# A change to a kernel

A Trainium2 kernel in raw Bass. Each change is traced through the code before it is run; then its result is given, and at the end why.

## The inputs

From the reference program:

~~~python
D_MODEL = 1024
BATCH = 1
SEQ = 512
DEPTH = 1
N_HEADS = 8
HEAD_DIM = 64
V_DIM = 2 * HEAD_DIM
QK_WIDTH = N_HEADS * 2 * HEAD_DIM
ATTN_WIDTH = N_HEADS * V_DIM
Q_BLOCK = 128
SSM_WIDTH = D_MODEL // 2
SSM_GROUP = 16
SSM_GROUPS = SSM_WIDTH // SSM_GROUP
SSM_STATE = 64
DT_MIN = 1e-3
DT_MAX = 1e-1
D_FF = 4 * D_MODEL
N_BUCKETS = 32
MAX_DISTANCE = 128
EPS = 1e-6
IN_WIDTH = 2 * QK_WIDTH + ATTN_WIDTH + SSM_WIDTH + 2 * D_MODEL
SPLITS = [QK_WIDTH, 2 * QK_WIDTH, 2 * QK_WIDTH + ATTN_WIDTH,
          2 * QK_WIDTH + ATTN_WIDTH + SSM_WIDTH,
          2 * QK_WIDTH + ATTN_WIDTH + SSM_WIDTH + D_MODEL]
kernel_name = 'hybrid_diffattn_s5_gated_block'
~~~

The reference program's inputs, by name, type and shape:

~~~text
x: float32 [1, 512, 1024]
g_mix: float32 [1, 1024]
w_in: float32 [1, 1024, 5632]
lambda_q1: float32 [1, 64]
lambda_k1: float32 [1, 64]
lambda_q2: float32 [1, 64]
lambda_k2: float32 [1, 64]
subln_g: float32 [1, 128]
rel_bias: float32 [32, 8]
ssm_a_re: float32 [1, 32, 64]
ssm_a_im: float32 [1, 32, 64]
ssm_log_dt: float32 [1, 32]
ssm_b_re: float32 [1, 32, 64, 16]
ssm_b_im: float32 [1, 32, 64, 16]
ssm_c_re: float32 [1, 32, 16, 64]
ssm_c_im: float32 [1, 32, 16, 64]
ssm_d: float32 [1, 512]
w_glu: float32 [1, 512, 2048]
w_out: float32 [1, 1024, 1024]
g_mlp: float32 [1, 1024]
w1: float32 [1, 1024, 4096]
w2: float32 [1, 4096, 1024]
g_final: float32 [1024]
~~~

## The kernel

This version passes the check below. Parts that the changes do not touch are left out, as marked.

~~~python
import math
from contextlib import ExitStack
import numpy as np
import concourse.bass as bass
from concourse import mybir
from concourse.alu_op_type import AluOpType as ALU
ACT = mybir.ActivationFunctionType
F32 = mybir.dt.float32
F32R = mybir.dt.float32r
P = 128
SEQ, D_MODEL = 512, 1024
N_HEADS, HEAD_DIM, V_DIM = 8, 64, 128
SSM_WIDTH, SSM_GROUP, SSM_GROUPS, SSM_STATE = 512, 16, 32, 64
# ... lines 14 to 18 left out
TOK = SEQ // P
KT = D_MODEL // P
UT = SSM_WIDTH // P
PAIRS = SSM_GROUPS // 2
CHUNK = 8
# ... lines 24 to 30 stand in the diff
U_SSM, U_V, U_GA, U_QK, U_GS, U_GLU, U_OUT, U_MLP = 0, 4, 12, 20, 36, 44, 52, 60
U_BT, U_TAPS, U_DRIVE = 10, 13, 15
CHUNKS_FF, UPS, TILES = 4, 8, 4
# ... lines 34 to 41 left out
B_SCORE, B_WT, B_O, B_QK, B_GATE, B_Y, B_S, B_T = 0, 2, 3, 4, 5, 7, 4, 4
# ... lines 43 to 50 left out
def build(nc, x, g_mix, w_in, lambda_q1, lambda_k1, lambda_q2, lambda_k2, subln_g, rel_bias,
# ... lines 52 to 55 left out
    at = {"next": base}
    def sb(name, shape, dt=F32, offset=None):
        size = 4 * int(np.prod(shape[1:]))
        if offset is None:
            offset = at["next"]
            at["next"] += (size + 31) // 32 * 32
        at[name] = offset
        return nc.alloc_sbuf_tensor_at(name, list(shape), dt, offset=offset)
    def sem(name):
        return ctx.enter_context(nc.semaphore(name))
    ident = sb("ident", [P, P])
    hT_hi = sb("hT_hi", [P, KT, SEQ], F32R)
    hT_lo = sb("hT_lo", [P, KT, SEQ], F32R)
    raw = sb("raw", [P, RING, 1024])
    w_hi = sb("w_hi", [P, RING, 1024], F32R)
    w_lo = sb("w_lo", [P, RING, 1024], F32R)
    mixA = sb("mixA", [P, TOK, D_MODEL])
    V = sb("V", [P, TOK, D_MODEL])
    u_sb = sb("u_sb", [P, TOK, SSM_WIDTH])
# ... lines 75 to 78 left out
    S = sb("S", [P, 2, PAIRS, CHUNKS])
# ... lines 80 to 90 left out
    cols = sb("cols", [P, 2 * KT + UT])
# ... lines 92 to 95 left out
    rstd = sb("rstd", [P, 3, TOK])
# ... lines 97 to 110 left out
    c_nat = sb("c_nat", [P, 2, UT, 2, SSM_STATE], offset=pt + 12288)
    c_pk = sb("c_pk", [P, 2, PAIRS, SSM_GROUP], offset=pt + 16384)
    oneh = sb("oneh", [N_BUCKETS, BIAS_W], offset=pt + 18432)
    frow = sb("frow", [N_HEADS, BIAS_W], offset=pt + 20992)
    cols_nat = sb("cols_nat", [2 * KT + UT, P], offset=pt + 23552)
    E_re = sb("E_re", [P, PAIRS, CHUNKS], offset=pt)
# ... lines 117 to 123 stand in the diff
    BL = sb("BL", [P, PAIRS, 2, CHUNK, SSM_GROUP], offset=at["mixA"])
    bt = sb("bt", [P, 4, PAIRS, SSM_GROUP], offset=at["S"])
    Bb = sb("Bb", [P, 2, PAIRS, SSM_GROUP], offset=at["S"] + 4096)
    turned_powers = sb("turned_powers", [P, CHUNK, 2, PAIRS], offset=at["S"] + 6144)
    bl_t = sb("bl_t", [P, 2, PAIRS, CHUNK, SSM_GROUP], offset=at["CL"])
    cl_t = sb("cl_t", [P, PAIRS, CHUNK + 1, SSM_GROUP], offset=at["u_sb"])
# ... lines 130 to 132 left out
    taps = sb("taps", [P, UT, TAPS * SSM_GROUP], offset=at["S"])
    toep = sb("toep", [P, SSM_GROUPS, P], offset=at["BT"])
    u_pairs = sb("u_pairs", [P, PAIRS, CHUNK, SSM_GROUP], offset=at["u_sb"])
    y_rows = sb("y_rows", [P, TOK, PAIRS, 2, SSM_GROUP], offset=at["u_sb"])
    em = sb("em", [P, 2, PAIRS, CHUNKS // 2], offset=pt + 16384)
    rt = sb("rt", [P, 4, PAIRS * CHUNKS], offset=at["CL"])
    CLx = sb("CLx", [P, 2, PAIRS, CHUNK * SSM_GROUP], offset=at["u_sb"])
# ... lines 140 to 142 left out
    yg = sb("yg", [P, UT, SEQ], offset=at["CL"])
    mixS = sb("mixS", [P, TOK, D_MODEL], offset=at["V"])
    gT_hi = sb("gT_hi", [P, UT, SEQ], F32R, offset=at["q_hi"])
    gT_lo = sb("gT_lo", [P, UT, SEQ], F32R, offset=at["bias"])
# ... lines 147 to 155 left out
    ones = sb("ones", [P, P], offset=at["mixA"] + 28672 + 2048)
# ... lines 157 to 162 left out
    ps = ctx.enter_context(nc.psum_tensor("ps", [P, 8, 512], F32))
    g1_col, g2_col, d_col = cols[:, 0:KT], cols[:, KT:2 * KT], cols[:, 2 * KT:2 * KT + UT]
    u_dram = nc.dram_tensor("u_dram", [SEQ, SSM_WIDTH], F32, kind="Internal").ap()
    y_dram = nc.dram_tensor("y_dram", [SEQ, SSM_WIDTH], F32, kind="Internal").ap()
    taps_dram = nc.dram_tensor("taps_dram", [SSM_WIDTH, TAPS * SSM_GROUP], F32, kind="Internal").ap()
    frow_dram = nc.dram_tensor("frow_dram", [N_HEADS, SKEW, BIAS_W], F32, kind="Internal").ap()
    x_in = [sem(f"x_in{t}") for t in range(TOK)]; cols_in = sem("cols_in"); x_again = sem("x_again")
# ... lines 170 to 175 left out
    frow_out = sem("frow_out"); frow_done = sem("frow_done"); frow_mm = sem("frow_mm")
    bias_in = [sem(f"bias_in{i}") for i in range(2)]
    raw_in = [sem(f"raw_in{i}") for i in range(RING)]
# ... lines 179 to 185 stand in the diff
    gates_done = sem("gates_done"); zt_used = sem("zt_used")
    cols_turned = sem("cols_turned"); cols_copied = sem("cols_copied")
    prep = sem("prep"); lam_dots = sem("lam_dots"); args_ready = sem("args_ready")
# ... lines 189 to 289 left out
        bank, c0 = ((B_SCORE + m, 0), (5, 256 * m), (B_SCORE + m, P), (6 + m, 0))[i]
# ... lines 291 to 301 left out
    def turn_y_bank(k):
        return (5, 6, 7, 4)[k]
# ... lines 304 to 310 stand in the diff
        else:
# ... lines 312 to 324 stand in the diff
        def load_bias(h):
            if h >= 2:
                sp.wait_ge(score_read, 2 * TOK * (h - 1))
            else:
                sp.wait_ge(taps_mm, 1)
                sp.wait_ge(frow_done, 16)
# ... lines 331 to 338 stand in the diff
            sp.dma_start(dst, src).then_inc(prm_in, 16)
        for src, dst in ((bass.AP(subln_g.tensor, 0, [[0, P], [1, V_DIM]]), gsub[:, :]),
# ... lines 341 to 351 left out
            sp.dma_start(dst, src).then_inc(consts_in, 16)
        def load_u():
            sp.wait_ge(u_stored, 16)
            for g2 in range(2):
                src = bass.AP(u_dram.tensor, 256 * g2, [[CHUNK * SSM_WIDTH, CHUNKS], [SSM_WIDTH, CHUNK], [1, 256]])
                dst = u_nat[64 * g2:64 * g2 + 64, :, :, :].rearrange("p t i h -> p t (i h)")
                sp.dma_start(dst, src).then_inc(u_loaded, 16)
        def store_taps():
            sp.wait_ge(taps_set, 2 * UT)
# ... lines 361 to 378 left out
        def move_y():
            sp.wait_ge(y_copied, UT)
            for g2 in range(2):
                dst = bass.AP(y_dram.tensor, 256 * g2, [[CHUNK * SSM_WIDTH, CHUNKS], [SSM_WIDTH, CHUNK], [1, 256]])
                src = y_sb[64 * g2:64 * g2 + 64, :, :, :].rearrange("p t i h -> p t (i h)")
                sp.dma_start(dst, src).then_inc(y_stored, 16)
# ... lines 385 to 387 left out
        for u in range(RING, U_MLP):
# ... lines 389 to 408 left out
            if u == U_OUT:
                sp.wait_ge(y_mm, UT)
# ... lines 411 to 416 left out
        for c in range(CHUNKS_FF):
            for n in range(UPS):
                if c == 0 and n < RING:
                    sp.wait_ge(w_lo_done, U_MLP + n - RING + 1)
                elif c == 0:
                    sp.wait_ge(y_turned, UT)
                else:
                    sp.wait_ge(t4_sum, 16 * c)
                    sp.wait_ge(w_lo_done, product_unit(c - 1, (2, 4, 5, 6)[n // 2], n % 2) + 1)
                load_block(n, up_source(c, n))
            if c:
                sp.wait_ge(w_lo_done, product_unit(c - 1, 3, 1) + 1)
            for i in range(2):
                sp.dma_start(T1_w[:, i, :].rearrange("p (k n) -> p k n", k=2), down_source(c, i)).then_inc(t1_in, 16)
            for m in range(UPS):
                sp.wait_ge(w_lo_done, up_unit(c, m) + 1)
# ... lines 433 to 447 left out
    N_PRM, N_CONST, N_COLS = 3, 13, 3
# ... lines 449 to 452 left out
    def half_cols(t, which):
        h = last_half(t) if which else 1 - last_half(t)
        return slice(512 * h, 512 * h + 512)
    @block.gpsimd
    def _(pool):
        nc.gpsimd.memset(ident[:, :], 0.0).then_inc(ident_set, 1)
        nc.gpsimd.memset(eps_t[:, :], EPS).then_inc(tiles_set, 1)
        nc.gpsimd.memset(halfpi[:, :], math.pi / 2).then_inc(tiles_set, 1)
        pool.wait_ge(ident_set, 1)
        nc.gpsimd.affine_select(out=ident[:, :], in_=ident[:, :], compare_op=ALU.not_equal, fill=1.0,
# ... lines 463 to 473 stand in the diff
        nc.gpsimd.memset(taps[:, :, 0:TAPS * SSM_GROUP - P], 0.0).then_inc(spread_set, 1)
        pool.wait_ge(y_loaded, 16)
# ... lines 476 to 478 left out
        for c in range(CHUNKS_FF):
# ... lines 480 to 488 left out
            pool.wait_ge(w_lo_done, product_unit(c, 0, 1) + 1)
# ... lines 490 to 493 left out
            pool.wait_ge(w_lo_done, product_unit(c, 1, 1) + 1)
# ... lines 495 to 510 left out
    def _(act):
        def col(src):
            return src.rearrange("(k p) -> k p", p=P)
        act.wait_ge(tiles_set, 2)
        nc.scalar.activation(osq[:, 0:1], eps_t[:, :], ACT.Sqrt)
# ... lines 516 to 531 stand in the diff
            act.wait_ge(raw_in[u % RING], 16 * (u // RING + 1))
            if u >= RING:
                act.wait_ge(unit_used, u - RING + 1)
            nc.scalar.activation(w_hi[:, u % RING, :], raw[:, u % RING, :], ACT.Identity).then_inc(w_hi_done, 1)
        def turn_hi(g, k, gain):
# ... lines 537 to 550 stand in the diff
                act.wait_ge(args_ready, 1)
                nc.scalar.activation(prm[:, 4, :], prm[:, 2, :], ACT.Exp).then_inc(prep_act, 1)
                act.wait_ge(lam_dots, 2)
                nc.scalar.activation(nlam[:, 2:4], nlam[:, 0:2], ACT.Exp).then_inc(prep_act, 1)
            if u == 2:
                act.wait_ge(args_ready, 3)
# ... lines 557 to 562 stand in the diff
            else:
                act.wait_ge(unit_used, U_V)
            nc.scalar.activation(u_sb[:, t, :].rearrange("p (g i h) -> p i g h", g=2, i=PAIRS),
                                 ps[:, B_S + t, :].rearrange("p (i g h) -> p i g h", g=2, i=PAIRS),
                                 ACT.Identity).then_inc(u_copied, 1)
        act.wait_ge(u_copied, TOK)
        act.dma_start(u_dram.rearrange("(t p) n -> p t n", p=P), u_sb[:, :, :]).then_inc(u_stored, 16)
        def pair_u():
            act.wait_ge(u_loaded, 32)
            nc.scalar.activation(u_pairs[:, :, :, :], u_nat[:, :, :, :].rearrange("p t i h -> p i t h"),
                                 ACT.Identity).then_inc(u_paired, 1)
        def copy_c():
            for ri in range(2):
                act.wait_ge(c_turned, ri + 1)
                for g2 in range(2):
                    rows = slice(64 * g2, 64 * g2 + 64)
                    src = ps[rows, 4 + ri, :].rearrange("p (t j g h) -> p (t j) g h", t=UT, g=2, h=SSM_GROUP)
                    nc.scalar.activation(c_pk[rows, ri, :, :], src[:, :, g2, :], ACT.Identity).then_inc(c_packed, 1)
        def copy_ut():
            for n in range(UT):
                act.wait_ge(ut_turned, n + 1)
                nc.scalar.activation(UTc[:, 4 * n:4 * n + 4, :].rearrange("p i c -> p (i c)"),
                                     ps[:, ut_bank(n), :], ACT.Identity).then_inc(ut_copied, 1)
        def keep_cl():
            act.wait_ge(CL_done, 2)
            for g2 in range(2):
                rows = slice(64 * g2, 64 * g2 + 64)
                nc.scalar.activation(CLx[rows, g2, :, :], CL[rows, g2, :, 1:CHUNK + 1, :].rearrange("p i t h -> p i (t h)"),
                                     ACT.Identity).then_inc(CL_kept, 1)
        def copy_bt(ri):
            for n in range(UT):
                act.wait_ge(bt_turned, UT * ri + n + 1)
                nc.scalar.activation(BT[:, 4 * n:4 * n + 4, ri, :],
                                     ps[:, B_S + n, :].rearrange("p (i s) -> p i s", i=4),
                                     ACT.Identity).then_inc(bt_copied, 1)
        for u in range(U_V, U_QK):
# ... lines 599 to 613 left out
            if last:
                for t in range(TOK):
                    wait_rows(act, c, t)
                    if c < 2:
                        nc.scalar.activation(V[:, t, 512 * c:512 * c + 512], ps[:, t, :],
                                             ACT.Identity).then_inc(nat_copied, 1)
                    else:
                        if c == 2:
                            act.wait_ge(bt_turned, 2 * UT)
                        nc.scalar.activation(mixA[:, t, 512 * (c - 2):512 * (c - 1)], ps[:, t, :], ACT.Tanh,
                                             scale=0.5).then_inc(nat_copied, 1)
        def copy_qk(v):
# ... lines 626 to 632 left out
            dst = (q_hi, k_hi)[v % 2][:, h % 2, :]
            nc.scalar.activation(dst, ps[:, qk_bank(v), :], ACT.Identity,
                                 scale=(HEAD_DIM ** -0.5 if v % 2 == 0 else 1.0)).then_inc(qk_copied, 1)
# ... lines 636 to 642 left out
        def copy_wT(n):
# ... lines 644 to 649 left out
            nc.scalar.activation(wT[:, n % 2, 0:L], ps[:, turned_bank(n), c0:c0 + L], ACT.Identity).then_inc(wT_copied, 1)
        def copy_y(b):
            act.wait_ge(y_mm, b + 1)
            nc.scalar.activation(y_sb[:, :, 4 * b:4 * b + 4, :].rearrange("p t i h -> p i t h"),
                                 ps[:, B_Y, :].rearrange("p (i t h) -> p i t h", i=4, t=CHUNK),
                                 ACT.Identity).then_inc(y_copied, 1)
        def square_o(h):
            act.wait_ge(pv_done, TOK * (h + 1))
            for i in range(TOK):
# ... lines 659 to 661 left out
                nc.scalar.activation(osq[:, :], ps[:, B_O, P * i:P * i + P], ACT.Square,
                                     scale=rinv[:, n % 8, 0:1],
                                     accum_out=ssq[:, i, h:h + 1]).then_inc(o_squared, 1)
        def gate_tanh(c, t):
            wait_rows(act, c, t)
            nc.scalar.activation(mixS[:, t, 512 * (c - 4):512 * (c - 3)], ps[:, gate_bank(c, t), :], ACT.Tanh,
                                 scale=0.5).then_inc(nat_copied, 1)
# ... lines 669 to 704 left out
        nc.scalar.activation(ssq[:, :, :], ssq[:, :, :], ACT.Sqrt, bias=eps_t[:, :],
                             scale=1.0 / V_DIM).then_inc(rsub_step, 1)
        for u in range(U_GS + 4, U_GLU):
            split_hi(u + 2)
            if u == U_GS + 4:
# ... lines 710 to 713 left out
                for k in range(UT):
                    act.wait_ge(gelu_done, k + 1)
                    nc.scalar.activation(gT_hi[:, k, :], yg[:, k, :], ACT.Identity).then_inc(gT_hi_done, 1)
        for t in range(TOK):
            gate_tanh(5, t)
        for u in range(U_GLU, U_OUT):
# ... lines 720 to 724 left out
            if (u - U_GLU) % 4 == 1:
                for t in range(TOK):
# ... lines 727 to 730 left out
                    nc.scalar.activation(zt[:, n % 2, :], ps[:, t, :], ACT.Tanh, scale=0.5).then_inc(nat_copied, 1)
# ... lines 732 to 752 left out
        def step_hi(g, src):
            act.wait_ge(unit_used, U_MLP + g - RING + 1)
            nc.scalar.activation(w_hi[:, g % RING, :], src, ACT.Identity).then_inc(w_hi_done, 1)
# ... lines 756 to 771 left out
        def f_hi(c, n):
# ... lines 773 to 778 left out
            nc.scalar.activation(out, src, ACT.Identity).then_inc(f_hi_done, 1)
        def sums_hi(c, q):
            act.wait_ge(f_sum, 4 * (TILES * c + q + 1))
            nc.scalar.activation(fa_hi[:, S1:S4 + 1, q, :], fsum[:, :, :], ACT.Identity).then_inc(f_hi_done, 1)
# ... lines 783 to 785 left out
        nc.scalar.activation(ms[:, 1, 1, :], ms[:, 1, 1, :], ACT.Sqrt, bias=eps_t[:, :],
                             scale=1.0 / D_MODEL).then_inc(x_rt, 1)
        up_hi(0, 3)
        act.wait_ge(rstd_spread, 1)
        nc.scalar.activation(rows_rstd[:, :], ps[:, 2, :], ACT.Identity).then_inc(rows_rstd_set, 1)
        def scale_out(t):
            act.wait_ge(x_rstd, TOK + t + 1)
            act.wait_ge(gained, t + 1)
            nc.scalar.activation(x2[:, t, half_cols(t, 0)], x2[:, t, half_cols(t, 0)], ACT.Identity,
                                 scale=rstd[:, 2, t:t + 1]).then_inc(out_ready, 1)
        def last_stats(t):
# ... lines 797 to 799 left out
            act.wait_ge(x_rt, TOK + 2)
            nc.scalar.activation(ms[:, 2, 1, t:t + 1], ms[:, 2, 1, t:t + 1], ACT.Sqrt,
                                 bias=ms[:, 2, 0, t:t + 1], scale=1.0 / D_MODEL).then_inc(x_rt, 1)
        for c in range(CHUNKS_FF):
# ... lines 804 to 816 left out
            for j in range(PRODUCTS):
# ... lines 818 to 829 left out
                if c == LAST_FF and j == 2:
                    act.wait_ge(f_lo_done, 3 * TILES * CHUNKS_FF)
                    for t in range(2):
                        product_done(act, c, 0, t)
                        nc.scalar.activation(whole[:, t, :], ps[:, t, :], ACT.Identity).then_inc(whole_set, 1)
# ... lines 835 to 838 left out
                if c == LAST_FF and j == 5:
# ... lines 840 to 843 left out
                    nc.scalar.activation(ms[:, 2, 0, :], ms[:, 2, 0, :], ACT.Identity, bias=eps_t[:, :],
                                         scale=1.0 / D_MODEL).then_inc(x_rt, 1)
# ... lines 846 to 850 left out
        act.wait_ge(x_rstd, TOK + 3)
        act.wait_ge(row2_gained, 1)
        nc.scalar.activation(x2[:, 2, half_cols(2, 1)], row2_gain[:, :], ACT.Identity,
                             scale=rstd[:, 2, 2:3]).then_inc(row2_ready, 1)
        last_stats(3)
        act.wait_ge(x_rstd, 2 * TOK)
        act.wait_ge(gained, TOK)
        for c0, done in ((512, row3_middle), (768, row3_sides)):
            part = x2[:, TOK - 1, c0:c0 + 256]
            nc.scalar.activation(part, part, ACT.Identity, scale=rstd[:, 2, TOK - 1:TOK]).then_inc(done, 1)
    @block.vector
    def _(dve):
# ... lines 863 to 865 left out
            ins.then_inc(prep, 1)
        def settle():
# ... lines 868 to 874 stand in the diff
            else:
# ... lines 876 to 896 stand in the diff
        def split_lo(n=1):
            for _ in range(n):
                u = lo_next[0]
                lo_next[0] += 1
                if u == U_V:
                    dve.wait_ge(w_lo_done, U_V)
                dve.wait_ge(w_hi_done, u + 1)
                TT(w_lo[:, u % RING, :], raw[:, u % RING, :], w_hi[:, u % RING, :].bitcast(F32),
                   ALU.subtract).then_inc(w_lo_done, 1)
# ... lines 906 to 931 left out
        link(STT(out=prow(RED), in0=prow(TURNS), scalar=-C1, in1=prow(TH), op0=ALU.mult, op1=ALU.add))
        settle()
        link(STT(out=prow(RED), in0=prow(TURNS), scalar=-C2, in1=prow(RED), op0=ALU.mult, op1=ALU.add))
        settle()
        link(STT(out=prow(RED), in0=prow(TURNS), scalar=-C3, in1=prow(RED), op0=ALU.mult, op1=ALU.add))
        settle()
        TS(prow(RED), prow(RED), 3.1415925, -3.1415925, ALU.min, ALU.max).then_inc(args_ready, 1)
        dve.wait_ge(args_ready, 2)
        STT(out=prow(ABS), in0=prow(RED), scalar=-1.0, in1=prow(RED), op0=ALU.mult,
            op1=ALU.max).then_inc(args_ready, 1)
# ... lines 942 to 973 left out
        TS(frow[:, 0:512], ps[0:N_HEADS, 5, :], 1.0, None, ALU.mult).then_inc(frow_out, 1)
        TS(frow[:, 512:BIAS_W], ps[0:N_HEADS, 6, 0:BIAS_W - 512], 0.0, MASKED, ALU.mult, ALU.add).then_inc(frow_out, 1)
# ... lines 976 to 987 left out
        TT(Bb[:, 0, :, :], bt[:, 0, :, :], bt[:, 1, :, :], ALU.subtract).then_inc(bb_done, 1)
# ... lines 989 to 1011 left out
        dve.wait_ge(turned, KT)
# ... lines 1013 to 1021 left out
        TT(BL[:, :, 0, :, :], BL[:, :, 0, :, :], bl_t[:, 0, :, :, :], ALU.subtract).then_inc(BL_done, 1)
# ... lines 1023 to 1028 left out
        for ri in range(2):
            for g2 in range(2):
                rows, cols = slice(64 * g2, 64 * g2 + 64), slice(16 * g2, 16 * g2 + 16)
                TS(bbd[rows, ri, :, cols], Bb[rows, ri, :, :], 1.0, None, ALU.mult).then_inc(bb_spread, 1)
        split_lo()
        dve.wait_ge(c_packed, 4)
        dve.wait_ge(ut_turned, UT)
# ... lines 1036 to 1050 left out
        STT(out=CL[:, 1, :, :, :], in0=CL[:, 1, :, :, :], scalar=-1.0, in1=cl_t[:, :, :, :],
            op0=ALU.mult, op1=ALU.subtract).then_inc(CL_done, 2)
# ... lines 1053 to 1115 left out
        for k, (src, e) in enumerate(((in_re, er), (in_im, ei), (in_im, er), (in_re, ei))):
# ... lines 1117 to 1229 left out
        for half in range(2):
            cols = slice(512 * half, 512 * half + 512)
# ... lines 1232 to 1264 left out
        def add_chunk(c, index):
            for t in range(TOK):
                wait_rows(dve, c, t)
                cols = slice(512 * (c % 2), 512 * (c % 2) + 512)
# ... lines 1269 to 1315 left out
        def plus(c, j, t, row, side, before):
            product_done(dve, c, j, t)
            dve.wait_ge(plus_done, max(0, before))
            cols = slice(512 * side, 512 * side + 512)
# ... lines 1320 to 1343 left out
        def join_p6():
# ... lines 1345 to 1348 left out
            for t in range(2):
                dve.wait_ge(p6_joined, t + 1)
                dve.wait_ge(plus_done, PLUS * (LAST_FF - 1) + 7 + t)
                TT(x2[:, t, 512:1024], x2[:, t, 512:1024], whole[:, t, :], ALU.subtract).then_inc(c12_joined, 1)
        def join_p7():
# ... lines 1354 to 1357 left out
            for t in range(2):
                dve.wait_ge(p7_joined, t + 1)
                dve.wait_ge(plus_done, PLUS * (LAST_FF - 1) + 4 + 2 * t)
                TT(x2[:, 2 + t, 512:1024], x2[:, 2 + t, 512:1024], whole[:, t, :], ALU.subtract).then_inc(c22_joined, 1)
        def row_rstd(t):
            dve.wait_ge(x_rt, TOK + 2 + t + 1)
            nc.vector.reciprocal(rstd[:, 2, t:t + 1], ms[:, 2, 1, t:t + 1]).then_inc(x_rstd, 1)
            dve.wait_ge(x_rstd, TOK + t + 1)
        def finish_half(t):
            dve.wait_ge(plus_done, PLUS * LAST_FF + 7 + t)
            cols = half_cols(t, 1)
# ... lines 1369 to 1374 left out
        dve.wait_ge(turned, 2 * KT)
        nc.vector.memset(ones[:, :], 1.0).then_inc(diag_set, 1)
        dve.wait_ge(x_rt, TOK + 1)
        nc.vector.reciprocal(rstd2[:, :], ms[:, 1, 1, :]).then_inc(scale_ready, 1)
        dve.wait_ge(scale_ready, 1)
        for t in range(TOK):
            TS(diag[:, t, :], ident[:, :], rstd2[:, t:t + 1], None, ALU.mult).then_inc(diag_set, 1)
# ... lines 1382 to 1450 left out
        TS(x2[:, 2, half_cols(2, 0)], x2[:, 2, half_cols(2, 0)], rstd[:, 2, 2:3], None, ALU.mult).then_inc(row2_ready, 1)
# ... lines 1452 to 1458 left out
    def _(pe):
        def mm3(dst, a_hi, a_lo, b_hi, b_lo, start, stop):
            nc.tensor.matmul(dst, a_hi, b_hi, start=start, stop=False)
            nc.tensor.matmul(dst, a_hi, b_lo, start=False, stop=False)
            return nc.tensor.matmul(dst, a_lo, b_hi, start=False, stop=stop)
        def col_mm(u, bank, ks):
            for k in ks:
                c = slice(P * k, P * k + P)
                mm = mm3(ps[:, bank, :], w_hi[:, u % RING, c], w_lo[:, u % RING, c],
                         hT_hi[:, k, :], hT_lo[:, k, :], k == 0, k == KT - 1)
            return mm
        def row_unit_mm(u, c, r, n_rows, hi, lo, ready, per_row, tiles=range(TOK)):
            if 0 in tiles:
                pe.wait_ge(w_lo_done, u + 1)
            for t in tiles:
                if r == 0:
                    nat_free(c, t)
                for k2 in range(2):
                    k = 2 * r + k2
                    if t == 0 and ready is not None:
                        pe.wait_ge(ready, per_row + k + 1)
                    wc = slice(512 * k2, 512 * k2 + 512)
                    tc_ = slice(P * t, P * t + P)
                    mm = mm3(ps[:, t, :], hi[:, k, tc_], lo[:, k, tc_], w_hi[:, u % RING, wc],
                             w_lo[:, u % RING, wc], r == 0 and k2 == 0, r == n_rows - 1 and k2 == 1)
                if r == n_rows - 1 and t < TOK - 1:
                    mm.then_inc(nat_ready, 1)
            if TOK - 1 in tiles:
                unit_done(mm)
        def unit_done(mm):
            mm.then_inc(unit_used, 1)
        COPIED = {0: 0, 1: 1, 2: 2, 3: 3, 4: 4, 5: 5, 6: 6, 8: 7}
# ... lines 1491 to 1497 stand in the diff
                    pe.wait_ge(wT_copied, TOK * (N_HEADS - 1))
                elif t == 1:
# ... lines 1500 to 1502 left out
            elif c == 5:
                if t < B_WT:
                    pe.wait_ge(score_read, 2 * BLOCKS)
                elif t == B_WT:
# ... lines 1507 to 1509 left out
            elif c - 1 in COPIED:
                pe.wait_ge(nat_copied, TOK * COPIED[c - 1] + t + 1)
            else:
                pe.wait_ge(nat_added, TOK * ADDED[c - 1] + t + 1)
        def turn(g, ks, src, ready, count):
# ... lines 1515 to 1574 stand in the diff
            for n, row in enumerate((4, 5, 6, 15, 16)):
                mm = nc.tensor.transpose(ps[:, 4, PAIRS * n:PAIRS * n + PAIRS], prm[:, row, :],
                                         ident[0:PAIRS, 0:PAIRS])
# ... lines 1578 to 1584 left out
        def turn_c():
            for ri in range(2):
# ... lines 1587 to 1590 left out
                for ut in range(UT):
                    mm = nc.tensor.transpose(ps[:, 4 + ri, P * ut:P * ut + P],
                                             c_nat[:, ri, ut, :, :].rearrange("p a s -> p (a s)"), ident[:, :])
                mm.then_inc(c_turned, 1)
        def turn_u():
            pe.wait_ge(u_paired, 1)
            for n in range(UT):
# ... lines 1598 to 1607 left out
        def turn_bl(ri):
            pe.wait_ge(BL_done, ri + 1)
            for n in range(UT):
                if ri:
                    pe.wait_ge(bt_copied, n + 1)
                else:
                    pe.wait_ge(ut_copied, UT)
# ... lines 1615 to 1618 left out
        def kernel_taps():
            pe.wait_ge(bb_spread, 4)
            pe.wait_ge(CL_done, 2)
            pe.wait_ge(bt_copied, UT + 1)
# ... lines 1623 to 1629 left out
        def drive():
            pe.wait_ge(bt_copied, 2 * UT)
# ... lines 1632 to 1657 left out
        def turn_y():
            pe.wait_ge(y_ordered, TOK)
            pe.wait_ge(y_copied, UT)
# ... lines 1661 to 1686 left out
        def qk_part(v, ks):
            u = U_QK + v
            if ks[0] == 0:
                pe.wait_ge(w_lo_done, u + 1)
# ... lines 1691 to 1753 left out
        def gate_tile(t):
            nat_free(4, t)
            for r in range(4):
                u = U_GS + r
                pe.wait_ge(w_lo_done, u + 1)
                for k2 in range(2):
                    k = 2 * r + k2
                    tc_, wc = slice(P * t, P * t + P), slice(512 * k2, 512 * k2 + 512)
# ... lines 1762 to 1767 left out
        for h in range(N_HEADS - 1):
# ... lines 1769 to 1783 left out
            if h < UT:
# ... lines 1785 to 1794 left out
        row_unit_mm(U_GS + 4, 5, 0, 4, hT_hi, hT_lo, None, 0, range(0, 1))
        pv(BLOCKS - 1)
        row_unit_mm(U_GS + 4, 5, 0, 4, hT_hi, hT_lo, None, 0, range(1, 2))
        turn_y()
        for u in range(U_GS + 4, U_GLU):
            row_unit_mm(u, 5, u - U_GS - 4, 4, hT_hi, hT_lo, None, 0, range(2, TOK) if u == U_GS + 4 else range(TOK))
        for u in range(U_GLU, U_OUT):
            n = u - U_GLU
            row_unit_mm(u, 6 + n // 2, n % 2, 2, gT_hi, gT_lo, gT_lo_done, 0)
            if n == 5:
                turn(1, range(0, 4), mixA, mixed_done, 16)
# ... lines 1806 to 1816 stand in the diff
            pe.wait_ge(diag_set, 1 + TOK)
            for t in range(TOK):
                mm = nc.tensor.matmul(ps[:, 2, P * t:P * t + P], ones[:, :], diag[:, t, :], start=True, stop=True)
            mm.then_inc(rstd_spread, 1)
        def up(c, n):
# ... lines 1822 to 1828 stand in the diff
                pe.wait_ge(plus_done, PLUS * (c - 1) + 9 + n)
            else:
                pe.wait_ge(f_relu, UPS * c + n - 1)
            for k in range(KT):
                w = slice(P * k, P * k + P)
# ... lines 1834 to 1848 stand in the diff
        def product(c, j):
            op = ORDER[j]
            if j:
                pe.wait_ge(f_lo_done, 3 * TILES * c + (11 if j == 1 else 12))
            for t in range(2):
                bank, rows = product_bank(c, j, t), slice(P * t, P * t + P)
                if c == 0 and j in (0, 2, 4):
                    if j == 0:
                        pe.wait_ge(f_relu, 3 + t)
# ... lines 1858 to 1864 stand in the diff
                    pe.wait_ge(plus_done, PLUS * c + 1 + t)
                elif j == 5 and c < LAST_FF:
                    pe.wait_ge(plus_done, PLUS * c + 4 + 2 * t)
                elif j == 5:
                    pe.wait_ge(p1_joined, t + 1)
                    pe.wait_ge(whole_set, t + 1)
                elif j == 6 and c < LAST_FF:
                    pe.wait_ge(plus_done, PLUS * c + 7 + t)
                elif j == 6:
                    pe.wait_ge(p6_joined, t + 1)
                for i in range(2):
                    u = product_unit(c, j, i)
                    if t == 0:
                        pe.wait_ge(w_lo_done, u + 1)
                    for k2 in range(2):
                        q, w = 2 * i + k2, slice(512 * k2, 512 * k2 + 512)
# ... lines 1881 to 1884 left out
                        mm = mm3(ps[:, bank, :], fa_hi[:, op, q, rows], fa_lo[:, op, q, rows],
                                 w_hi[:, u % RING, w], w_lo[:, u % RING, w], begins, ends and q == TILES - 1)
# ... lines 1887 to 1916 left out
~~~

## The check

Each version is built for the chip and then run in the instruction-level simulator with its race detector on. The run must end, and the outputs must be finite and agree with the reference within bounds. A version can fail by a data race, a semaphore race, a deadlock, NaN or inf, wrong values, a read of memory that it has not written, or a refusal by the build. The simulator fills memory that was never written with NaN and refuses most reads of bytes that still belong to an earlier tile. The race detector takes semaphore waits and drains, with what follows from them, as order. Queue order serves between TensorE's matmuls and transposes, except in the row-tile case below; on another engine it does not order a compute instruction's write after an earlier compute instruction's read, whatever the distance. It also counts as data races, when nothing orders them, two engines on one PSUM bank and 32-partition quadrant, reads included; two matmuls from different row tiles of one tiling mode into one bank and quadrant; and two Pool instructions in which different Q7 cores both read or both write the same 16 partitions, the cores being counted from each operand's start partition. A wait on an engine's compute instruction covers its earlier compute instructions. Most reads of SBUF or PSUM bytes last written under another tensor's name are refused, padding included.

## Change 1, to the kernel above

~~~diff
--- before.py
+++ after.py
@@ -24,7 +24,6 @@
 CHUNKS = SEQ // CHUNK
 TAPS = 2 * CHUNK - 1
 BIAS_W = 640
-FIRST_LO = 512
 SKEW = 32
 BLOCKS = N_HEADS * TOK
 RING = 4
@@ -117,7 +116,6 @@
     E_im = sb("E_im", [P, PAIRS, CHUNKS], offset=pt + 4096)
     bbd = sb("bbd", [P, 2, PAIRS, 32], offset=pt + 8192)
     decay = sb("decay", [P, PAIRS, CHUNKS], offset=pt + 12288)
-    x_diag = sb("x_diag", [P, P], offset=at["u_sb"])
     lamv = sb("lamv", [P, 2, 2, HEAD_DIM], offset=at["BT"])
     rb = sb("rb", [N_BUCKETS, N_HEADS], offset=at["BT"] + 1024)
     dtt = sb("dtt", [PAIRS, 2, 2], offset=at["BT"] + 1088)
@@ -179,7 +177,7 @@
     w_hi_done = sem("w_hi_done"); w_lo_done = sem("w_lo_done"); unit_used = sem("unit_used")
     ident_set = sem("ident_set"); tiles_set = sem("tiles_set")
     x_squared = sem("x_squared"); x_sq = sem("x_sq"); ms_sum = sem("ms_sum")
-    scale_ready = sem("scale_ready"); x_rt = sem("x_rt"); x_rstd = sem("x_rstd"); x_scaled = sem("x_scaled"); first_lo = sem("first_lo")
+    scale_ready = sem("scale_ready"); x_rt = sem("x_rt"); x_rstd = sem("x_rstd"); x_scaled = sem("x_scaled")
     turned = sem("turned"); hT_hi_done = sem("hT_hi_done"); hT_lo_done = sem("hT_lo_done")
     u_ready = sem("u_ready"); u_copied = sem("u_copied")
     nat_ready = sem("nat_ready"); nat_copied = sem("nat_copied"); nat_added = sem("nat_added")
@@ -304,7 +302,14 @@
     def turn_bank(g, k):
         if g == 2 and k >= 4:
             return k - 4
-        return (B_T + k) % 8 if g == 0 else B_T + k % 4
+        return B_T + k % 4
+    B_COLS, B_FREE = 7, 6
+    def x_turned(p, k):
+        return ps[:, k % 4, 256 * (k // 4):256 * (k // 4) + 256]
+    def pair_cols(p):
+        return slice(256 * p, 256 * p + 256)
+    def h_count(g, k):
+        return KT * (g + 1) + k + 1 if g else k + 1
     def wait_rows(eng, c, t):
         if t < TOK - 1:
             eng.wait_ge(nat_ready, (TOK - 1) * c + t + 1)
@@ -312,13 +317,11 @@
             eng.wait_ge(unit_used, last_unit(c) + 1)
     @block.sync
     def _(sp):
-        for t in range(TOK):
+        def load_x(t):
             sp.dma_start(mixA[:, t, :], x[0, P * t:P * t + P, :]).then_inc(x_in[t], 16)
         def load_raw(u):
             if u >= RING:
                 sp.wait_ge(w_lo_done, u - RING + 1)
-            if u == RING:
-                sp.wait_ge(first_lo, 1)
             dst = raw[:, u % RING, :]
             src = unit_source(u)
             sp.dma_start(dst.rearrange("p (k n) -> p k n", k=src.shape[1]), src).then_inc(raw_in[u % RING], 16)
@@ -331,8 +334,11 @@
             for p0 in range(0, P, SKEW):
                 src = bass.AP(frow_dram.tensor, h * SKEW * BIAS_W + P - 1 - p0, [[BIAS_W - 1, SKEW], [1, SEQ]])
                 sp.dma_start(bias[p0:p0 + SKEW, h % 2, :], src).then_inc(bias_in[h % 2], 16)
-        for u in range(RING):
-            load_raw(u)
+        for p in range(2):
+            load_x(2 * p)
+            load_x(2 * p + 1)
+            load_raw(2 * p)
+            load_raw(2 * p + 1)
         for src, dst in ((ssm_log_dt[0].rearrange("(i two) -> i two", two=2), dtt[:, 0, :]),
                          (ssm_a_re[0].rearrange("(i two) s -> i (two s)", two=2), prm[:, 0, :]),
                          (ssm_a_im[0].rearrange("(i two) s -> i (two s)", two=2), prm[:, 1, :])):
@@ -463,11 +469,11 @@
                                 base=0, pattern=[[-1, P]], channel_multiplier=1).then_inc(ident_set, 1)
         nc.gpsimd.memset(powers[:, 0, 0, :], 1.0).then_inc(tiles_set, 1)
         nc.gpsimd.memset(powers[:, 0, 1, :], 0.0).then_inc(tiles_set, 1)
-        for u in range(U_V):
-            pool.wait_ge(w_hi_done, u + 1)
-            c = slice(FIRST_LO if u == 0 else 0, 1024)
-            nc.gpsimd.tensor_tensor(w_lo[:, u % RING, c], raw[:, u % RING, c],
-                                    w_hi[:, u % RING, c].bitcast(F32), ALU.subtract).then_inc(w_lo_done, 1)
+        u = U_V - 1
+        pool.wait_ge(w_hi_done, U_V)
+        pool.wait_ge(w_lo_done, U_V - 1)
+        nc.gpsimd.tensor_tensor(w_lo[:, u, :], raw[:, u, :], w_hi[:, u, :].bitcast(F32),
+                                ALU.subtract).then_inc(w_lo_done, 1)
         pool.wait_ge(prm_turned, 1)
         pool.wait_ge(bb_done, 2)
         nc.gpsimd.memset(bbd[:, :, :, :], 0.0).then_inc(spread_set, 1)
@@ -516,16 +522,19 @@
         for src, dst in ((col(g_mix[0]), cols_nat[0:KT, :]), (col(g_mlp[0]), cols_nat[KT:2 * KT, :]),
                          (col(ssm_d[0]), cols_nat[2 * KT:, :])):
             act.dma_start(dst, src).then_inc(cols_in, 16)
-        for t in range(TOK):
+        def x_stats(t):
             act.wait_ge(x_in[t], 16)
             nc.scalar.activation(V[:, t, :], mixA[:, t, :], ACT.Square,
                                  accum_out=ms[:, 0, 0, t:t + 1]).then_inc(x_squared, 1)
             act.wait_ge(x_squared, t + 1)
             nc.scalar.activation(ms[:, 0, 1, t:t + 1], ms[:, 0, 0, t:t + 1], ACT.Sqrt, bias=eps_t[:, :],
                                  scale=1.0 / D_MODEL).then_inc(x_rt, 1)
-        act.wait_ge(cols_turned, 1)
-        nc.scalar.activation(cols[:, :], ps[:, turn_bank(0, KT - 1), 0:2 * KT + UT],
-                             ACT.Identity).then_inc(cols_copied, 1)
+        def x_hi(p, k):
+            act.wait_ge(turned, 4 * p + k % 4 + 1)
+            if k >= 4:
+                act.wait_ge(hT_lo_done, KT * p + k - 3)
+            nc.scalar.activation(hT_hi[:, k, pair_cols(p)], x_turned(p, k), ACT.Identity,
+                                 scale=g1_col[:, k:k + 1]).then_inc(hT_hi_done, 1)
         def split_hi(u):
             if u >= N_UNITS:
                 return
@@ -537,14 +546,26 @@
             act.wait_ge(turned, KT * g + k + 1)
             kw = {} if gain is None else {"scale": gain[:, k:k + 1]}
             nc.scalar.activation(hT_hi[:, k, :], ps[:, turn_bank(g, k), :], ACT.Identity, **kw).then_inc(hT_hi_done, 1)
+        x_stats(0)
+        x_stats(1)
+        act.wait_ge(cols_turned, 1)
+        nc.scalar.activation(cols[:, :], ps[:, B_COLS, 0:2 * KT + UT], ACT.Identity).then_inc(cols_copied, 1)
         split_hi(0)
         act.wait_ge(cols_copied, 1)
+        for k in range(0, 4):
+            x_hi(0, k)
+        split_hi(1)
+        x_stats(2)
+        split_hi(2)
+        for k in range(4, 6):
+            x_hi(0, k)
+        x_stats(3)
+        for k in range(6, KT):
+            x_hi(0, k)
+        split_hi(3)
         for k in range(KT):
-            turn_hi(0, k, g1_col)
-            if k == 2:
-                split_hi(1)
+            x_hi(1, k)
         for u in range(U_SSM, U_V):
-            split_hi(u + 2)
             if u == 0:
                 act.wait_ge(prm_in, 16 * N_PRM)
                 nc.scalar.activation(dtt[:, 1, :], dtt[:, 0, :], ACT.Exp).then_inc(prep_act, 1)
@@ -557,6 +578,8 @@
                 nc.scalar.activation(prm[:, 6, :], prm[:, 8, :], ACT.Sin).then_inc(prep_act, 1)
                 nc.scalar.activation(prm[:, 5, :], prm[:, 9, :], ACT.Sin, bias=halfpi[0:PAIRS, :],
                                      scale=-1.0).then_inc(prep_act, 1)
+            if u >= 2:
+                split_hi(u + 2)
         for t in range(TOK):
             if t < TOK - 1:
                 act.wait_ge(u_ready, t + 1)
@@ -868,7 +891,7 @@
             dve.wait_ge(prep, steps[0])
         TT, TS, STT = nc.vector.tensor_tensor, nc.vector.tensor_scalar, nc.vector.scalar_tensor_tensor
         def turn_lo(g, k, gain):
-            dve.wait_ge(hT_hi_done, KT * g + k + 1)
+            dve.wait_ge(hT_hi_done, h_count(g, k))
             src, hi = ps[:, turn_bank(g, k), :], hT_hi[:, k, :].bitcast(F32)
             if gain is None:
                 ins = TT(hT_lo[:, k, :], src, hi, ALU.subtract)
@@ -876,21 +899,36 @@
                 ins = STT(out=hT_lo[:, k, :], in0=src, scalar=gain[:, k:k + 1], in1=hi,
                           op0=ALU.mult, op1=ALU.subtract)
             ins.then_inc(hT_lo_done, 1)
-        for t in range(TOK):
+        def x_scale(t):
             dve.wait_ge(x_rt, t + 1)
             nc.vector.reciprocal(rstd[:, 0, t:t + 1], ms[:, 0, 1, t:t + 1]).then_inc(x_rstd, 1)
             dve.wait_ge(x_rstd, t + 1)
-            if t < TOK - 1:
-                TS(mixA[:, t, :], mixA[:, t, :], rstd[:, 0, t:t + 1], None, ALU.mult).then_inc(x_scaled, 1)
-            else:
-                dve.wait_ge(ident_set, 2)
-                TS(x_diag[:, :], ident[:, :], rstd[:, 0, t:t + 1], None, ALU.mult).then_inc(x_scaled, 1)
-        dve.wait_ge(w_hi_done, 1)
-        TT(w_lo[:, 0, 0:FIRST_LO], raw[:, 0, 0:FIRST_LO], w_hi[:, 0, 0:FIRST_LO].bitcast(F32),
-           ALU.subtract).then_inc(first_lo, 1)
+            TS(mixA[:, t, :], mixA[:, t, :], rstd[:, 0, t:t + 1], None, ALU.mult).then_inc(x_scaled, 1)
+        def first_lo(u):
+            dve.wait_ge(w_hi_done, u + 1)
+            TT(w_lo[:, u, :], raw[:, u, :], w_hi[:, u, :].bitcast(F32), ALU.subtract).then_inc(w_lo_done, 1)
+        def x_lo(p, k):
+            dve.wait_ge(hT_hi_done, KT * p + k + 1)
+            STT(out=hT_lo[:, k, pair_cols(p)], in0=x_turned(p, k), scalar=g1_col[:, k:k + 1],
+                in1=hT_hi[:, k, pair_cols(p)].bitcast(F32), op0=ALU.mult, op1=ALU.subtract).then_inc(hT_lo_done, 1)
+        x_scale(0)
+        x_scale(1)
+        first_lo(0)
         dve.wait_ge(cols_copied, 1)
+        x_lo(0, 0)
+        x_lo(0, 1)
+        first_lo(1)
+        x_lo(0, 2)
+        x_lo(0, 3)
+        x_scale(2)
+        first_lo(2)
+        x_lo(0, 4)
+        x_lo(0, 5)
+        x_scale(3)
+        x_lo(0, 6)
+        x_lo(0, 7)
         for k in range(KT):
-            turn_lo(0, k, g1_col)
+            x_lo(1, k)
         def prow(i):
             return prm[:, i, :]
         lo_next = [U_V]
@@ -1491,7 +1529,7 @@
         ADDED = {7: 0, 9: 1, 10: 2, 11: 3}
         def nat_free(c, t):
             if c == 0:
-                pe.wait_ge(hT_lo_done, KT)
+                pe.wait_ge(hT_lo_done, 2 * KT)
             elif c == 4:
                 if t == 0:
                     pe.wait_ge(qk_lo_done, 2 * N_HEADS)
@@ -1515,60 +1553,58 @@
             pe.wait_ge(ready, count)
             for k in ks:
                 if k >= 4:
-                    pe.wait_ge(hT_lo_done, KT * g + k - 3)
+                    pe.wait_ge(hT_lo_done, h_count(g, k - 4))
                 elif g == 1:
                     pe.wait_ge(qk_copied, 2 * N_HEADS)
                     pe.wait_ge(nat_copied, 5 * TOK)
                     pe.wait_ge(gelu_done, UT)
                 elif g == 2:
-                    pe.wait_ge(hT_lo_done, 2 * KT)
+                    pe.wait_ge(hT_lo_done, h_count(1, KT - 1))
                 for t in range(TOK):
                     mm = nc.tensor.transpose(ps[:, turn_bank(g, k), P * t:P * t + P], src[:, t, P * k:P * k + P],
                                              ident[:, :])
                 mm.then_inc(turned, 1)
-        def turn_x(t, k):
-            dst, src = ps[:, turn_bank(0, k), P * t:P * t + P], mixA[:, t, P * k:P * k + P]
-            if t == TOK - 1:
-                return nc.tensor.matmul(dst, src, x_diag[:, :], start=True, stop=True)
-            return nc.tensor.transpose(dst, src, ident[:, :])
-        def turn_identity(t, n):
+        def turn_identity(n):
             for _ in range(n):
-                nc.tensor.transpose(ps[:, turn_bank(0, 0), P * t:P * t + P], ident[:, :], ident[:, :])
+                nc.tensor.transpose(ps[:, B_FREE, 0:P], ident[:, :], ident[:, :])
+        def turn_x(t):
+            p, c = t // 2, P * (t % 2)
+            pe.wait_ge(x_scaled, t + 1)
+            for b in range(4):
+                if p and t % 2 == 0:
+                    pe.wait_ge(hT_lo_done, b + 5)
+                for k in (b, b + 4):
+                    mm = nc.tensor.transpose(x_turned(p, k)[:, c:c + P], mixA[:, t, P * k:P * k + P], ident[:, :])
+                if t % 2:
+                    mm.then_inc(turned, 1)
         pe.wait_ge(ident_set, 2)
-        turn_identity(0, 24)
-        for t in range(TOK):
-            if t == 2:
-                turn_identity(t, 8)
-            pe.wait_ge(x_scaled, t + 1)
-            for k in range(KT - 1):
-                mm = turn_x(t, k)
-                if t == TOK - 1:
-                    mm.then_inc(turned, 1)
-            if t == 0:
-                pe.wait_ge(cols_in, 16 * N_COLS)
-                nc.tensor.transpose(ps[:, turn_bank(0, KT - 1), 0:2 * KT + UT], cols_nat[:, :],
-                                    ident[0:2 * KT + UT, 0:2 * KT + UT]).then_inc(cols_turned, 1)
-        pe.wait_ge(cols_copied, 1)
-        for t in range(TOK):
-            mm = turn_x(t, KT - 1)
-        mm.then_inc(turned, 1)
-        pe.wait_ge(first_lo, 1)
-        for u in range(U_SSM, U_V):
-            for t in range(TOK):
-                if u == U_SSM:
-                    pe.wait_ge(hT_lo_done, t + 1)
-                for k in (2 * u, 2 * u + 1):
-                    if t == 0:
-                        if u or k:
-                            pe.wait_ge(w_lo_done, u + 1)
-                        pe.wait_ge(hT_lo_done, k + 1)
-                    tc_, wc = slice(P * t, P * t + P), slice(512 * (k % 2), 512 * (k % 2) + 512)
-                    mm = mm3(ps[:, B_S + t, :], hT_hi[:, k, tc_], hT_lo[:, k, tc_], w_hi[:, u, wc], w_lo[:, u, wc],
-                             k == 0, k == KT - 1)
-                if t == TOK - 1:
-                    unit_done(mm)
-                elif u == U_V - 1:
-                    mm.then_inc(u_ready, 1)
+        turn_identity(24)
+        turn_x(0)
+        pe.wait_ge(cols_in, 16 * N_COLS)
+        nc.tensor.transpose(ps[:, B_COLS, 0:2 * KT + UT], cols_nat[:, :],
+                            ident[0:2 * KT + UT, 0:2 * KT + UT]).then_inc(cols_turned, 1)
+        turn_x(1)
+        turn_identity(6)
+        for p in range(2):
+            if p:
+                pe.wait_ge(cols_copied, 1)
+            for u in range(U_SSM, U_V):
+                if p == 0:
+                    if u == U_V - 1:
+                        turn_x(2)
+                        turn_x(3)
+                    pe.wait_ge(w_lo_done, u + 1)
+                for t in (2 * p, 2 * p + 1):
+                    for k in (2 * u, 2 * u + 1):
+                        if t == 2 * p:
+                            pe.wait_ge(hT_lo_done, KT * p + k + 1)
+                        tc_, wc = slice(P * t, P * t + P), slice(512 * (k % 2), 512 * (k % 2) + 512)
+                        mm = mm3(ps[:, B_S + t, :], hT_hi[:, k, tc_], hT_lo[:, k, tc_], w_hi[:, u, wc], w_lo[:, u, wc],
+                                 k == 0, k == KT - 1)
+                    if t == TOK - 1:
+                        unit_done(mm)
+                    elif u == U_V - 1:
+                        mm.then_inc(u_ready, 1)
         def turn_prm():
             pe.wait_ge(prm_ready, 1)
             pe.wait_ge(u_copied, 1)
@@ -1806,11 +1842,11 @@
         for u in range(U_OUT, U_MLP):
             n = u - U_OUT
             if n == 1:
-                row_unit_mm(u, 10, 1, 4, hT_hi, hT_lo, hT_lo_done, KT, range(0, 2))
+                row_unit_mm(u, 10, 1, 4, hT_hi, hT_lo, hT_lo_done, 2 * KT, range(0, 2))
                 turn(1, range(4, 8), mixA, mixed_done, 32)
-                row_unit_mm(u, 10, 1, 4, hT_hi, hT_lo, hT_lo_done, KT, range(2, TOK))
+                row_unit_mm(u, 10, 1, 4, hT_hi, hT_lo, hT_lo_done, 2 * KT, range(2, TOK))
             else:
-                row_unit_mm(u, 10 + n // 4, n % 4, 4, hT_hi, hT_lo, hT_lo_done, KT)
+                row_unit_mm(u, 10 + n // 4, n % 4, 4, hT_hi, hT_lo, hT_lo_done, 2 * KT)
             if n == 6:
                 turn(2, range(0, 4), x2, nat_added, 3 * TOK)
         def spread_rstd():
@@ -1822,7 +1858,7 @@
             u, bank = up_unit(c, n), up_bank(c, n)
             pe.wait_ge(w_lo_done, u + 1)
             if c == 0 and n < 4:
-                pe.wait_ge(hT_lo_done, 2 * KT + (3, 4, 5, 6)[n])
+                pe.wait_ge(hT_lo_done, 3 * KT + (3, 4, 5, 6)[n])
             elif c == 0:
                 pe.wait_ge(f_relu, (0, 0, 0, 0, 1, 2, 5, 6)[n])
             elif n < 2:
@@ -1834,15 +1870,15 @@
                 if c == 0 and n == 0 and k >= 4:
                     if k == 4:
                         turn(2, range(4, 8), x2, nat_added, 4 * TOK)
-                    pe.wait_ge(hT_hi_done, 2 * KT + k + 1)
+                    pe.wait_ge(hT_hi_done, h_count(2, k))
                     nc.tensor.matmul(ps[:, bank, :], w_hi[:, u % RING, w], hT_hi[:, k, :], start=False, stop=False)
                     nc.tensor.matmul(ps[:, bank, :], w_lo[:, u % RING, w], hT_hi[:, k, :], start=False, stop=False)
-                    pe.wait_ge(hT_lo_done, 2 * KT + k + 1)
+                    pe.wait_ge(hT_lo_done, h_count(2, k))
                     mm = nc.tensor.matmul(ps[:, bank, :], w_hi[:, u % RING, w], hT_lo[:, k, :], start=False,
                                           stop=(k == KT - 1))
                     continue
                 if c == 0 and n == 0:
-                    pe.wait_ge(hT_lo_done, 2 * KT + k + 1)
+                    pe.wait_ge(hT_lo_done, h_count(2, k))
                 mm = mm3(ps[:, bank, :], w_hi[:, u % RING, w], w_lo[:, u % RING, w], hT_hi[:, k, :], hT_lo[:, k, :],
                          k == 0, k == KT - 1)
             unit_done(mm)
@@ -1858,7 +1894,7 @@
                     elif j == 2:
                         pe.wait_ge(rows_rstd_set, 1)
                     else:
-                        pe.wait_ge(hT_lo_done, 2 * KT + t + 1)
+                        pe.wait_ge(hT_lo_done, h_count(2, t))
                 if j == 1:
                     pe.wait_ge(f_relu, UPS * c + 7 + t)
                 elif j == 3:
~~~

### Trace

1. The hunks in order.
 - The constant `FIRST_LO`, the tile `x_diag` (in `u_sb`) and the semaphore `first_lo` go.
 - `turn_bank` loses its g == 0 case. `B_COLS` = 7, `B_FREE` = 6, `x_turned`, `pair_cols` and `h_count` arrive.
 - SP interleaves x rows 0,1, raw 0,1, x rows 2,3, raw 2,3, and drops the `first_lo` wait.
 - Pool makes only `w_lo` slot 3. DVE makes slots 0 to 2.
 - ACT and DVE treat x in two pairs of row tiles, 256 columns each. `hT_hi_done` and `hT_lo_done` reach 16 for g = 0, not 8.
 - ACT moves `split_hi(u + 2)` behind the preparation work for u >= 2.
 - PE gets a new `turn_x`, `turn_identity` and a two-pass SSM product. Waits on the hT counters gain 8.

2. PSUM layout. `x_turned(p, k)` lies in bank k % 4, columns 0:256 for k < 4 and 256:512 above, so banks 0 to 3. The products go to `B_S + t` = 4..7. Pass p = 0 writes banks 4 and 5, pass p = 1 banks 6 and 7. The column transpose is in bank 7 and the warm-up in bank 6. The fp32 transposes only overwrite, and no accumulation is open in their banks.

3. `turned`. For t = 1 the four b values each increment after both k = b and k = b + 4, giving 1..4. For t = 3 they give 5..8. `x_hi(p, k)` waits 4p + k % 4 + 1: (0,0) waits 1, (0,7) waits 4, (1,5) waits 6. Each count names its bank, and in-order matmul completion covers the even row tile's transposes. The total is 8, so `dve.wait_ge(turned, KT)` before BL overwrites mixA still means all x transposes, and g = 1 still starts at 9.

4. Can ACT and DVE meet in one bank? DVE reads `x_turned(0, 0)` in bank 0 and ACT's `x_hi(0, 4)` reads the same bank. ACT waits `hT_lo_done` >= KT*p + k - 3 = 1, which is `x_lo(0, 0)` complete. (0,7) waits 4 and (1,4) waits 9. In the other direction `x_lo(p, k)` waits `hT_hi_done` 8p + k + 1. For `x_hi(1, 0)` against `x_lo(0, 4)`, ACT needs `turned` 5, and PE had waited `hT_lo_done` 5 beforehand. All three pairings are ordered.

5. PE rewriting banks 0 to 3 for pair 1: `turn_x(2)` waits b + 5, so bank 0 waits 5 and bank 3 waits 8. That is the last reader `x_lo(0, b + 4)`, which itself follows `x_hi(0, b + 4)`. `turn_x(3)` follows on PE, and no reader enters a bank before its new `turned` count.

6. Bank 7: ACT copies cols after `cols_turned`, and PE's first write there is in p = 1, behind `pe.wait_ge(cols_copied, 1)`. Bank 6 has only PE writes until then. The 20-row transpose and the full-array product in bank 7 are separated by that same wait.

7. Startup as a possible cycle.
 - ACT runs x_stats(0), x_stats(1), then waits `cols_turned`. PE gives it after `turn_x(0)`, which needs `x_scaled` 1, and DVE's `x_scale(0)` needs only `x_rt` 1.
 - DVE scales row tile 1 before `first_lo(0)`, so PE reaches `turned` 1..4 and ACT passes `x_hi(0,0..3)`, split_hi(1), x_stats(2), split_hi(2).
 - DVE matches: lo 1, 2, `first_lo(1)` (w_hi 2), lo 3, 4, x_scale(2) (x_rt 3), `first_lo(2)` (w_hi 3), lo 5 and 6 against `x_hi(0,4)` and `x_hi(0,5)`, which need lo 1 and 2.
 - x_stats(3) follows on ACT and x_scale(3) on DVE, then k = 6, 7.
 - ACT's split_hi(3) needs only raw 3, which SP loads without a wait.

8. PE in p = 0: u = 0 waits w_lo 1 and lo 1, 2; u = 1 waits w_lo 2 and lo 3, 4; u = 2 waits w_lo 3 and lo 5, 6. At u = 3, `turn_x(2)` and `turn_x(3)` need x_scaled 3, 4 and lo 5..8, none of which needs pair 1 transposed. Then w_lo 4 comes from Pool, which needs w_hi 4. `x_hi(1, 0)` gets `turned` 5 from the already issued `turn_x(3)`. No cycle appears.

9. `w_lo_done` has two incrementing engines. DVE gives 1..3, Pool waits `U_V - 1` = 3 before giving 4, and `split_lo` waits `U_V` = 4 before DVE's fifth. The handovers are ordered, so each threshold has one meaning.

10. Raw slot 0 without the sem: `load_raw(4)` waits `w_lo_done` 1, and `first_lo(0)` now subtracts all 1024 columns in one instruction after ACT's read. Slot 3 is reloaded by unit 7 on count 4, Pool's. In `w_hi`, `split_hi(4)` waits `unit_used` 1, given only at t = 3, hence in p = 1 after the last use of unit 0. In p = 1 the slots 0 to 3 were already awaited in p = 0.

11. Operand coverage. p = 0 products read hT columns 0:256 at counts k + 1; p = 1 reads 256:512 at 8 + k + 1, awaited at t = 2 and valid for t = 3. `start` is k == 0 in each bank and `stop` is k == 7. `u_ready` fires for t = 0, 1 in p = 0 and t = 2 in p = 1, giving 3, and the last row tile uses `unit_used` 4. ACT's waits agree.

12. Does moving `split_hi(4)` behind the sines stall DVE? It now follows `act.wait_ge(args_ready, 3)`. The printed DVE lines from RED to ABS contain no `split_lo`, so the third increment does not wait for w_hi 5 there. Lines 906 to 931 are left out.

13. Shifted counters. g = 1 gives 17..24, g = 2 gives 25..32. `h_count(1, k)` = 17 + k and `h_count(2, k)` = 25 + k. `row_unit_mm` with 2*KT waits 16 + k + 1; `up` waits 24 + 3 and so on; `nat_free(0)` waits 16, which frees banks 0 to 3 from `x_lo(1, 7)`. All printed uses match. Whether an unprinted line waits on an hT counter cannot be seen.

14. The removed `dve.wait_ge(ident_set, 2)`: DVE reads ident later for `diag`. It is ordered through `hT_hi_done`, `turned` and PE's own wait on `ident_set` 2. In `x_scale(t)` the in-place write of mixA follows `x_rt`, which follows ACT's Square by `x_squared`. Row tile 3 is now scaled directly, giving the same value as the diagonal product. Operands: DVE has one PSUM input in `x_lo`, and Pool touches only SBUF.

15. Names: `cols` is assigned inside the DVE function, but `x_lo` uses `g1_col` and `pair_cols`, so it is safe. `first_lo` is now a local DVE function and its printed semaphore uses are gone.

16. Weighing: no printed line fails. The riskiest new access is ACT and DVE sharing a bank in `x_turned`, closed by `act.wait_ge(hT_lo_done, KT * p + k - 3)` and by PE's `hT_lo_done, b + 5`. The residual risk is an unseen stale hT count. The forecast is a pass.

Verdict before the run: it passes the check (chance of passing: 86 in 100).

### Result

The version passed the check. It also gave the right result on a Trainium2 chip.

## Why change 1 passed

A near version failed with a data race:

~~~text
PsumBankConflict: PSUM bank conflict (core 0): PE WRITE(ps) and the earlier Activation READ(ps) both use PSUM bank 2, partitions 0-31, and nothing orders them: the earlier instruction is Activation instruction #23 and engine PE is only synchronized with Activation instructions through #20.
Prior Instruction I-680 : ACT Activation wait:S[hT_lo_done]>=3 out=[dt.float32r@hT_hi_50_set+3072:[[4096, 128], [1, 256]]] in=[dt.float32@ps_set+1280:[[4096, 128], [1, 256]], 0, dt.float32@cols_74_set+6:[[20, 128], [1, 1]], 0] func=ActivationFunctionType.Identity  update:S[hT_hi_done]++1
[cut]
~~~

From that version to this one:

~~~diff
--- before.py
+++ after.py
@@ -1572,7 +1572,7 @@
             pe.wait_ge(x_scaled, t + 1)
             for b in range(4):
+                if p and t % 2 == 0:
+                    pe.wait_ge(hT_lo_done, b + 5)
                 for k in (b, b + 4):
-                    if p and t % 2 == 0:
-                        pe.wait_ge(hT_lo_done, k + 1)
                     mm = nc.tensor.transpose(x_turned(p, k)[:, c:c + P], mixA[:, t, P * k:P * k + P], ident[:, :])
                 if t % 2:
~~~

The risk is PE rewriting banks 0 to 3 for the second pair while ACT or DVE still reads the first. Bank b holds both k = b and k = b + 4, so its last reader is `x_lo(0, b + 4)`, which itself waited for `x_hi(0, b + 4)`. `pe.wait_ge(hT_lo_done, b + 5)` names exactly that count before either transpose into the bank.

The near version waited `k + 1` per k, guarding columns instead of the bank. Before its bank 2 write for k = 2 it waited only 3. The message's ACT read has input offset 1280 = 2 * 512 + 256, output offset 3072 = 6 * 512 and a wait of 3, so it is `x_hi(0, 6)`. PE had earlier waited 6, both in the product for u = 2 and for k = 5. That covers `x_hi(0, 5)`, #20; `x_stats(3)` issues two instructions, and `x_hi(0, 6)` is #23. Banks 0 and 1 were therefore covered already, and bank 2 was the first exposed. With `b + 5` PE waits 7 there.

The deciding rule, two engines on one bank and quadrant even at different columns, is in the message and in the Trainium skill's page "PSUM — Partial Sum Buffer", which reports a hardware error on trn2. The near version on a chip: not run.

The trace in hindsight. The forecast was right. Step 5 decided it: bank 0 waits 5, bank 3 waits 8, each the last reader's count; recounted, bank 2 waits 7. Step 4 supplies the ACT side, with waits 4 for (0,7) and 9 for (1,4), both correct. Step 12 rested partly on left-out lines 906 to 931, and step 13 left open an unprinted wait on an hT counter. The result settles both for the checker: no such wait caused a deadlock, a race or a wrong value. The chip run gave right results too.

To carry over. When a change packs two transposed tiles into one PSUM bank, check that the wait before reusing the bank covers the last reader of either half, on every engine, and not only the reader of the columns being rewritten.
